# A change to a kernel

A Trainium2 kernel in raw Bass. Each change is traced through the code before it is run; then its result is given, and at the end why.

## The inputs

From the reference program:

~~~python
D_MODEL = 1024
BATCH = 1
SEQ = 512
DEPTH = 4
CHUNK = 64
N_MIXERS = 3
RMS_EPS = 1e-6
ROPE_THETA = 500000.0
NEG_INF = -1e30
D_FF = 4 * D_MODEL
MLA_HEADS = 8
MLA_NOPE = 128
MLA_ROPE = 64
MLA_V = 128
MLA_Q_LORA = 384
MLA_KV_LORA = 256
Q_BLOCK = 128
LRU_WIDTH = D_MODEL
LRU_BLOCKS = 8
LRU_BLOCK = LRU_WIDTH // LRU_BLOCKS
CONV_WIDTH = 4
LRU_C = 8.0
SWA_Q_HEADS = 16
SWA_KV_HEADS = 4
SWA_HEAD_DIM = D_MODEL // SWA_Q_HEADS
SWA_ROT_DIM = SWA_HEAD_DIM // 4
SWA_WINDOW = 128
SWA_WIN_CHUNKS = SWA_WINDOW // CHUNK
N_MLA_LAYERS = (DEPTH + 2) // 3
N_LRU_LAYERS = (DEPTH + 1) // 3
N_SWA_LAYERS = DEPTH // 3
kernel_name = 'hybrid_mla_rglru_swa_chunk_causal'
~~~

The reference program's inputs, by name, type and shape:

~~~text
x: float32 [1, 512, 1024]
positions: int32 [1, 512]
norm_mix: float32 [4, 1024]
norm_mlp: float32 [4, 1024]
norm_final: float32 [1024]
mla_w_in: float32 [2, 1024, 704]
mla_q_norm: float32 [2, 384]
mla_kv_norm: float32 [2, 256]
mla_w_uq: float32 [2, 384, 1536]
mla_w_ukv: float32 [2, 256, 2048]
mla_w_o: float32 [2, 1024, 1024]
lru_w_in: float32 [1, 1024, 2048]
lru_conv_w: float32 [1, 4, 1024]
lru_conv_b: float32 [1, 1024]
lru_w_rgate: float32 [1, 8, 128, 128]
lru_b_rgate: float32 [1, 1024]
lru_w_igate: float32 [1, 8, 128, 128]
lru_b_igate: float32 [1, 1024]
lru_lambda: float32 [1, 1024]
lru_w_out: float32 [1, 1024, 1024]
swa_w_in: float32 [1, 1024, 1536]
swa_b_in: float32 [1, 1536]
swa_sinks: float32 [1, 16]
swa_w_o: float32 [1, 1024, 1024]
swa_b_o: float32 [1, 1024]
mlp_w1: float32 [4, 1024, 4096]
mlp_w2: float32 [4, 4096, 1024]
~~~

## The kernel

This version passes the check below. Parts that the changes do not touch are left out, as marked.

~~~python
from contextlib import ExitStack
import numpy as np
import concourse.bass as bass
from concourse import mybir
ALU = mybir.AluOpType
ACT = mybir.ActivationFunctionType
AX = mybir.AxisListType
F32 = mybir.dt.float32
F32R = mybir.dt.float32r
I32 = mybir.dt.int32
P = 128
D = 1024
T = 512
KC = D // P
# ... lines 15 to 36 left out
PAIR = 2 * T
# ... lines 38 to 40 left out
BLOCK = 2 * T
# ... lines 42 to 80 left out
def turn_parts():
# ... lines 82 to 84 left out
    for bits in (14, 26, 38, 50):
        unit = 1 << (200 - bits)
        part = (left + unit // 2) // unit
        parts.append(part / (1 << bits))
# ... lines 89 to 94 left out
class Operand:
    def __init__(self, role, raw, others=(), made=None):
        self.role, self.raw, self.others, self.made = role, raw, others, made
def weight_plan():
    raws, ops, raw_starts = [], [], []
    sums = 0
    phase = 0
    def plain(u):
        raw = Raw(u, phase)
        raws.append(raw)
        ops.append(Operand("tail" if u[0] == "mla_in_tail" else "plain", raw))
        raw.freed = len(ops)
# ... lines 107 to 110 left out
    def seven(i, at):
        nonlocal sums
        a, q, e, b = (Raw(("w1_block", i, half, at + n, BLOCK), phase, True)
                      for half, n in ((0, 0), (0, HALF), (1, HALF), (1, 0)))
        raws.extend((a, q, e, b))
        ops.append(Operand("A11", a, (q,)))
# ... lines 117 to 125 stand in the diff
        sums += 4
    def mlp(i):
        for s in range(SLICES):
            for g in range(2):
                if s == g == 0:
# ... lines 131 to 156 left out
    for phase, (kind, i) in enumerate(PHASES):
        raw_starts.append(len(raws))
        {"mla": lambda: mla(i), "lru": lru, "swa": swa, "mlp": lambda: mlp(i), "final": lambda: None}[kind]()
    raw_starts.append(len(raws))
# ... lines 161 to 164 left out
        raw.after = free_at[raw.slot]
# ... lines 166 to 168 left out
    return raws, ops, raw_starts
EXTRA = 2
# ... lines 171 to 176 left out
    def add(self, name, k=1):
        self.n[name] = self.n.get(name, 0) + k
    def now(self, name):
        return self.n.get(name, 0)
def need(eng, sem, value):
    if not isinstance(value, int) or value > 0:
        eng.wait_ge(sem, value)
def trunk(nc, A):
    raws, ops, raw_starts = weight_plan()
    with ExitStack() as ctx:
# ... lines 187 to 190 left out
        psum = ctx.enter_context(nc.psum_tensor("psum", [P, 4 * PAIR], F32))
# ... lines 192 to 195 left out
        u_hi = sb("u_hi", [P, KC * T], F32R)
        with nc.sbuf_tensor("u_lo_f32", [P, KC * T], F32) as u_lo_f32:
            pass
        u_lo = sb("u_lo", [P, KC * T], F32R)
# ... lines 200 to 223 left out
        def chunk(t, k, n=1):
            return t[:, k * T:(k + n) * T]
# ... lines 226 to 232 left out
        mlp_m = cut(("turned", 6 * BLOCK), ("relu", 2 * PAIR), ("tables", 1792 + T), ("raw", EXTRA * BLOCK))
        assert 8 * BLOCK + T + 1792 + EXTRA * BLOCK <= ARENA
        c11, c21, c12, c22 = (chunk(mlp_m["relu"], n) for n in range(4))
        first_tokens, other_tokens = chunk(mlp_m["relu"], 0, 2), chunk(mlp_m["relu"], 2, 2)
# ... lines 237 to 240 left out
        T4 = H12
        def block_chunk(t, k):
            half = t[:, k // 4 * 2 * BLOCK:(k // 4 + 1) * 2 * BLOCK]
            return half.rearrange("p (j k t) -> p k j t", j=2, k=4)[:, k % 4]
        first_half, other_half = u_hi_f32[:, 2 * BLOCK:4 * BLOCK], u_lo_f32[:, 2 * BLOCK:4 * BLOCK]
        def of_tokens(half, j):
            return half.rearrange("p (k j t) -> p j k t", j=2, t=HALF)[:, j]
# ... lines 248 to 253 stand in the diff
            if raw.slot < SLOTS:
                return w_raw[:, raw.slot * UNIT:raw.slot * UNIT + raw.unit[-1]]
            at = raw.slot - SLOTS
            return mlp_m["raw"][:, at * BLOCK:(at + 1) * BLOCK]
# ... lines 258 to 294 left out
        def area(a):
            return psum[:, a * PAIR:(a + 1) * PAIR]
        def bank(a, b=0):
            return psum[:, a * PAIR + b * T:a * PAIR + (b + 1) * T]
# ... lines 299 to 314 left out
        turned_made = sem("turned_made")
        turned_hi_done = sem("turned_hi_done")
        turned_ready = sem("turned_ready")
        c_copied = sem("c_copied")
        c_added = sem("c_added")
# ... lines 320 to 322 left out
        psum_done = sem("psum_done")
        area_free = [sem(f"area_free{a}") for a in range(5)]
# ... lines 325 to 330 left out
        root_done = sem("root_done")
# ... lines 332 to 341 left out
        u_ready = sem("u_ready")
        x_ready = sem("x_ready")
# ... lines 344 to 352 left out
        vec_step = sem("vec_step")
# ... lines 354 to 397 left out
        UHI = [chunk(u_hi, k) for k in range(KC)]
        ULO = [chunk(u_lo, k) for k in range(KC)]
# ... lines 400 to 412 left out
        jobs = {"adds": 0}
# ... lines 414 to 420 left out
        def _(sp):
# ... lines 422 to 444 left out
            def load():
                raw = raws[c.now("raw")]
                u, landed = raw.unit, w_loaded[raw.slot]
                need(sp, w_ready, raw.after)
# ... lines 449 to 457 left out
                elif u[0] == "mla_uq":
# ... lines 459 to 505 left out
        def _(pe):
            c = Counts()
            def claim(a):
                need(pe, area_free[a], c.now(f"area{a}"))
# ... lines 510 to 581 left out
            def norm_sums(a, spare=0):
                def run():
                    if spare:
                        need(pe, area_free[a], c.now(f"area{a}"))
# ... lines 586 to 588 left out
                    c.add("sums")
                    pe.wait_ge(sums_hi_done, c.now("sums"))
                    nc.tensor.matmul(to, ones_r[:, :], ssq_hi[:, :], start=True, stop=False)
                    pe.wait_ge(sums_lo_done, c.now("sums"))
# ... lines 593 to 630 left out
            def units_of_u(kp):
                pe.wait_ge(u_ready, c.now("u_ready") + (2 if kp < 2 else 4))
            def down(g):
                square_group((0, 1) if g == 0 else (2, 3), UHI, ULO, units_of_u if g == 0 else anything)
                if g == 1:
                    c.add("u_ready", 4)
            def seven_products(g, layer):
                xy, own = (0, 1) if g == 0 else (2, 3)
                r = c.now("rounds")
                c.add("rounds")
                def group(to, tokens, begun):
                    next_unit_ready()
                    wh, wl = unit()
                    for m in range(2):
                        for k in range(4):
                            at = slice(k * HALF + m * P, k * HALF + (m + 1) * P)
                            kt = slice(k * HALF, (k + 1) * HALF)
                            mm = product(to[:, m * HALF:(m + 1) * HALF], (wh[:, at], wl[:, at]),
                                         (tokens[0][:, kt], tokens[1][:, kt]), not begun and m == k == 0,
                                         m == 1 and k == 3, skip=True)
                    mm.then_inc(unit_done, 1)
                    c.add("tensor_unit")
                claim(xy)
                group(bank(xy, 0), H11, False)
                claim(own)
                jobs["round", r] = c.now(f"area{xy}"), c.now(f"area{own}")
                pe.wait_ge(turned_ready, 4 * layer + 2)
                group(bank(own, 0), T3, False)
                pe.wait_ge(c_copied, 3 * r + 1)
                pe.wait_ge(turned_ready, 4 * layer + 3)
                group(bank(xy, 0), T2, True)
                group(bank(xy, 1), H21, False)
                pe.wait_ge(c_copied, 3 * r + 2)
                group(bank(xy, 0), T1, True)
                pe.wait_ge(c_copied, 3 * r + 3)
                pe.wait_ge(turned_ready, 4 * layer + 4)
                group(bank(own, 0), T4, True)
                pe.wait_ge(c_added, 2 * r + 2)
                group(bank(xy, 0), H22, True)
            def mlp(layer, last):
                square_group((0, 1), BLOCK_HI, BLOCK_LO, h_chunks, {3: norm_sums(3, 1)}, blocks=True)
                c.add("h", 8)
                for s in range(SLICES):
                    if s:
                        seven_products(0, layer)
                    seven_products(1, layer)
# ... lines 677 to 686 left out
            def turn_x(b):
# ... lines 688 to 690 left out
                if b == 0:
                    pe.wait_ge(x_ready, 4 * (SLICES * sum(k == "mlp" for k, _ in PHASES) - 1))
# ... lines 693 to 695 left out
            def down_by_rows():
                claim(0)
                for kp in range(4):
# ... lines 699 to 701 left out
                    elif kp == 3:
# ... lines 703 to 731 left out
                c.add("u_ready", 4)
                jobs["last u"] = c.now("u_ready")
# ... lines 734 to 736 left out
            def mla(j):
# ... lines 738 to 740 left out
                for kq in range(2):
                    next_unit_ready()
                    wh, wl = (w.rearrange("p (a n) -> p a n", n=256) for w in unit())
                    for kk in range(4):
                        k = 4 * kq + kk
                        if k == KC - 1 and j == 0:
                            rotary_angles(0, 2)()
                            jobs["mla", j, "tables area"] = c.now("area2")
# ... lines 749 to 790 left out
                def latent_sums():
                    claim(3)
                    jobs["mla", j, "sums area"] = c.now("area3")
# ... lines 794 to 800 left out
                    summed("sums")
# ... lines 802 to 835 left out
                def scores(i):
# ... lines 837 to 867 left out
                    jobs["mla", j, "scores areas", i] = c.now("area2"), c.now("area3")
# ... lines 869 to 890 left out
                def weighted(i):
                    pe.wait_ge(area_free[2], c.now("area2"))
# ... lines 893 to 976 left out
                jobs["mla", j, "before out"] |= {name: c.now(name) for name in ("psum_done", "area2", "area3", "area4")}
# ... lines 978 to 980 left out
            def lru():
# ... lines 982 to 985 left out
                jobs["xb", 3], jobs["xb", 2] = c.now("area3"), c.now("area2")
# ... lines 987 to 994 left out
                def gates_and_input(g):
# ... lines 996 to 1001 left out
                    jobs["gate", g] = c.now("area2"), c.now("area3")
# ... lines 1003 to 1006 left out
                for g, kp in LRU_OUT:
                    pe.wait_ge(u_ready, c.now("u_ready") + kp + 1)
# ... lines 1009 to 1023 left out
                c.add("u_ready", 4)
            def swa():
# ... lines 1026 to 1085 left out
                def transposes(i):
# ... lines 1087 to 1096 left out
                    jobs["swa", "turned area", i] = c.now("area2")
                def weighted(i):
                    pe.wait_ge(area_free[2], jobs["swa", "turned area", i])
# ... lines 1100 to 1166 left out
                jobs["swa", "before out"] |= {name: c.now(name) for name in ("psum_done", "area2", "area3", "area4")}
# ... lines 1168 to 1174 left out
            for n, (kind, i) in enumerate(PHASES):
                if kind == "mla":
                    mla(i)
                elif kind == "mlp":
                    mlp(i, last=n + 2 == len(PHASES))
                elif kind == "lru":
                    lru()
                elif kind == "swa":
                    swa()
                passed.append(dict(c.n))
        @block.vector
        def _(dve):
            c = Counts()
            def link(ins):
                ins.then_inc(vec_step, 1)
                c.add("vec_step")
                dve.wait_ge(vec_step, c.now("vec_step"))
            def free(ins, a):
                ins.then_inc(area_free[a], 1)
                c.add(f"area{a}")
            def exact(t):
                return t.bitcast(F32)
            def split(n):
                for _ in range(n):
                    if c.now("unit") == len(ops):
                        return
                    op = ops[c.now("unit")]
                    tile = raw_tile(op.raw)
                    at = c.now("unit") % SLOTS * UNIT
                    to = slice(at, at + op.raw.unit[-1])
                    dve.wait_ge(w_hi_done, c.now("unit") + 1)
                    if op.role == "tail":
                        raw, high, low = (w.rearrange("p (a n) -> p a n", a=4) for w in (tile, w_hi[:, to], w_lo[:, to]))
                        nc.vector.tensor_tensor(low[:, :, 0:P], raw[:, :, 0:P], exact(high[:, :, 0:P]), ALU.subtract)
                        ropes = slice(P, P + ROPE)
                        ins = nc.vector.tensor_tensor(high[:, :, P + ROPE:], raw[:, :, ropes],
                                                      exact(high[:, :, ropes]), ALU.subtract)
                    else:
                        ins = nc.vector.tensor_tensor(w_lo[:, to], tile, exact(w_hi[:, to]), ALU.subtract)
                    ins.then_inc(w_ready, 1)
                    c.add("unit")
                    if op.role == "A11":
                        a21, = op.others
                        dve.wait_ge(w_loaded[a21.slot], a21.landed)
                        nc.vector.tensor_tensor(tile, tile, raw_tile(a21), ALU.add).then_inc(sums_made, 1)
                    elif op.role == "A11+A21":
                        a22, _ = op.others
                        dve.wait_ge(w_loaded[a22.slot], a22.landed)
                        nc.vector.tensor_tensor(tile, tile, raw_tile(a22), ALU.add).then_inc(sums_made, 1)
                    elif op.role == "A11+A21+A22":
# ... lines 1225 to 1231 stand in the diff
                c.add("psum_done")
                dve.wait_ge(psum_done, c.now("psum_done"))
            def units_passed(n):
                c.add("tensor_unit", n)
                dve.wait_ge(unit_done, c.now("tensor_unit"))
            def prepare(p, gain, blocks=False):
                for k in (2 * p, 2 * p + 1):
# ... lines 1239 to 1243 left out
                    nc.vector.scalar_tensor_tensor(out=low, in0=rows, scalar=col(*gain(k)),
                                                   in1=exact(high), op0=ALU.mult, op1=ALU.subtract
# ... lines 1246 to 1251 left out
            def root_ready():
                c.add("root")
                dve.wait_ge(root_done, c.now("root"))
            def sums_lo():
                c.add("sums")
                dve.wait_ge(sums_hi_done, c.now("sums"))
                nc.vector.tensor_tensor(ssq_lo, ssq[:, :], exact(ssq_hi), ALU.subtract).then_inc(sums_lo_done, 1)
            def norm_rows():
                sum_ready()
                root_ready()
                free(nc.vector.tensor_scalar(var[:, :], bank(2), 1.0 / D, EPS, ALU.mult, ALU.add), 2)
                link(nc.vector.reciprocal(root[:, :], root[:, :]))
                newton(rstd[:, :], root[:, :], var[:, :], rstd2[:, :])
            def norm_var():
# ... lines 1266 to 1272 stand in the diff
            def by_tokens(to, row):
                dve.wait_ge(const_loaded, 32)
                blocks = var[:, :].rearrange("p (b n) -> p b n", b=QB)
                link(nc.vector.tensor_tensor(blocks, row[:, :].rearrange("p (b n) -> p b n", b=QB),
                                             ident.unsqueeze(1).to_broadcast([P, QB, P]), ALU.mult))
# ... lines 1278 to 1282 left out
            def diagonal(to, t, ready):
                nc.vector.tensor_tensor(to[:, :].rearrange("p (b n) -> p b n", b=QB),
                                        ident.unsqueeze(1).to_broadcast([P, QB, P]),
                                        exact(t).unsqueeze(2).to_broadcast([P, QB, P]), ALU.mult).then_inc(ready, 1)
            def norm_columns(out, a, n, inner=False, scale=1.0, spread=True):
                sum_ready()
                if inner:
                    free(nc.vector.scalar_tensor_tensor(out=var4, in0=bank(a)[:, 0:QB], scalar=1.0 / n, in1=rstd2_4,
                                                        op0=ALU.mult, op1=ALU.mult), a)
                else:
                    free(nc.vector.tensor_scalar(var4, bank(a)[:, 0:QB], 1.0 / n, None, ALU.mult), a)
                dve.wait_ge(area_free[a], c.now(f"area{a}"))
                nc.vector.tensor_scalar(var4, var4, EPS, None, ALU.add).then_inc(var_ready, 1)
                root_ready()
# ... lines 1297 to 1304 left out
                link(nc.vector.tensor_tensor(scales_lo, out, exact(scales_hi), ALU.subtract))
                diagonal(diag_lo, scales_lo, diag_lo_ready)
                if not inner:
                    link(nc.vector.tensor_tensor(rstd2_4, rstd4, rstd4, ALU.mult))
            def spread_in(to, a=2):
                sum_ready()
                free(nc.vector.tensor_copy(to, bank(a)), a)
                dve.wait_ge(area_free[a], c.now(f"area{a}"))
# ... lines 1313 to 1325 stand in the diff
                    if q == 0:
                        sum_ready()
                    else:
                        units_passed(4)
                    free(nc.vector.tensor_tensor(two(other_tokens), two(area(a)), twice(rstd2[:, :]), ALU.mult), a)
                    dve.wait_ge(area_free[a], c.now(f"area{a}"))
                    nc.vector.tensor_tensor(chunk(x, 2 * a, 2), chunk(x, 2 * a, 2), other_tokens, ALU.add
                                            ).then_inc(x_ready, 1)
                    dve.wait_ge(x_ready, jobs["adds"] + 1)
                    jobs["adds"] += 1
            def add_rows(g, b):
                if g == 1:
                    dve.wait_ge(last_bank, b + 1)
                elif b == 0:
                    sum_ready()
                elif b == 2:
# ... lines 1342 to 1347 left out
            def rows_down():
# ... lines 1349 to 1356 left out
                dve.wait_ge(x_ready, 4 * (SLICES * sum(k == "mlp" for k, _ in PHASES) - 1))
                dve.wait_ge(u_ready, jobs["last u"])
# ... lines 1359 to 1367 left out
            def turned_lo(to, source):
                c.add("turned_hi")
                dve.wait_ge(turned_hi_done, c.now("turned_hi"))
                nc.vector.tensor_tensor(by_chunk(to[1]), source, exact(by_chunk(to[0])), ALU.subtract
                                        ).then_inc(turned_ready, 1)
            def product_passed():
                c.add("tensor_unit")
                dve.wait_ge(unit_done, c.now("tensor_unit"))
            def u_lo_of(g, j):
                c.add("u_hi")
                dve.wait_ge(u_hi_done, c.now("u_hi"))
                block = (first_tokens, other_tokens)[j]
                nc.vector.tensor_tensor(tokens_of(u_lo, g, j), by_chunk(block), exact(tokens_of(u_hi, g, j)),
                                        ALU.subtract).then_inc(u_ready, 1)
            def seven_products(g):
                xy, own = (0, 1) if g == 0 else (2, 3)
                r = c.now("rounds")
# ... lines 1385 to 1396 stand in the diff
                dve.wait_ge(c_copied, 3 * r + 1)
                nc.vector.tensor_tensor(c11, bank(xy, 1), c11, ALU.add).then_inc(c_added, 1)
                split(1)
                product_passed()
                dve.wait_ge(c_copied, 3 * r + 3)
                nc.vector.tensor_tensor(c22, c22, bank(xy, 0), ALU.subtract).then_inc(c_added, 1)
                split(1)
                product_passed()
                free(nc.vector.tensor_tensor(c21, bank(own, 0), c21, ALU.subtract), own)
                split(1)
                u_lo_of(g, 0)
# ... lines 1408 to 1413 stand in the diff
                nc.vector.tensor_tensor(b11, b11, b12, ALU.subtract).then_inc(turned_made, 1)
                sums_lo()
                c.add("gained", 4)
                dve.wait_ge(gained_done, c.now("gained"))
                nc.vector.tensor_tensor(b12, b12, b22, ALU.subtract).then_inc(turned_made, 1)
                split(1)
                turned_lo(T1, b11)
                turned_lo(T3, b12)
                nc.vector.scalar_tensor_tensor(out=b11, in0=b11, scalar=-1.0, in1=b22, op0=ALU.mult,
                                               op1=ALU.subtract).then_inc(turned_made, 1)
# ... lines 1424 to 1441 stand in the diff
                    if s + 1 == SLICES:
                        break
                    split(4)
                    add_scaled(0)
                    split(4)
# ... lines 1447 to 1456 left out
            def add_product(gain, bias=None, units=(4, 4)):
                for g in range(2):
                    for q in range(2):
# ... lines 1460 to 1464 left out
                        if bias is None:
                            free(nc.vector.tensor_tensor(chunk(x, 2 * a, 2), chunk(x, 2 * a, 2), area(a), ALU.add), a)
                        else:
# ... lines 1468 to 1472 left out
                            free(add, a)
# ... lines 1474 to 1476 left out
            def rotate(rows, swapped, a, scratch, wide=False):
                f = two if wide else (lambda t: t)
                tab = (lambda t: twice(t[:, :])) if wide else (lambda t: t[:, :])
                free(nc.vector.tensor_tensor(f(scratch), f(swapped), tab(sin), ALU.mult), a)
# ... lines 1481 to 1488 left out
            def head_lo(o_hi, o_lo):
# ... lines 1490 to 1492 left out
                free(nc.vector.tensor_tensor(o_lo, bank(3, 1), exact(o_hi), ALU.subtract), 4)
            def mla(j, gain):
# ... lines 1495 to 1505 left out
                def lo(t, a, b):
                    g = col("q_norm", 3 * j + t) if t < 3 else col("kv_norm", 2 * j + t - 3)
                    c.add("u_hi")
                    dve.wait_ge(u_hi_done, c.now("u_hi"))
                    return nc.vector.scalar_tensor_tensor(out=ULO[t], in0=bank(a, b), scalar=g, in1=exact(UHI[t]),
                                                          op0=ALU.mult, op1=ALU.subtract)
                c.add("psum_done")
                c.add("tensor_unit", 4)
                for t in range(4):
                    ins = lo(t, t // 2, t % 2)
                    if t % 2:
                        free(ins, t // 2)
# ... lines 1518 to 1523 left out
                free(nc.vector.tensor_tensor(k_raw, bank(3, 1), rope, ALU.add), 3)
# ... lines 1525 to 1530 left out
                def query_lo(n):
# ... lines 1532 to 1534 left out
                    nc.vector.tensor_tensor(chunk(q_lo, at, 2), area(0), exact(chunk(q_hi, at, 2)), ALU.subtract
# ... lines 1536 to 1545 left out
                def key_rope_lo():
                    c.add("rope_hi")
                    dve.wait_ge(rope_hi_done, c.now("rope_hi"))
                    nc.vector.tensor_tensor(ROPE_KLO, k_raw, exact(ROPE_KHI), ALU.subtract)
                def latent_scales():
                    done("sums")
# ... lines 1552 to 1555 left out
                    dve.wait_ge(area_free[3], jobs["mla", j, "sums area"])
                    nc.vector.tensor_scalar(var8, var8, EPS, None, ALU.add).then_inc(var_ready, 1)
                    root_ready()
# ... lines 1559 to 1562 left out
                    nc.vector.tensor_tensor(scales_lo, token_scale, exact(scales_hi), ALU.subtract
# ... lines 1564 to 1575 left out
                def query_rope_lo(n):
# ... lines 1577 to 1580 left out
                    nc.vector.tensor_tensor(ROPE_Q[s][down, :], q_raw[up, :], exact(ROPE_Q[s][up, :]), ALU.subtract)
                    nc.vector.tensor_tensor(ROPE_Q[s + 1][up, :], q_raw[down, :], exact(ROPE_Q[s + 1][down, :]),
                                            ALU.subtract).then_inc(ropes_ready, 1)
# ... lines 1584 to 1587 left out
                def key_lo(n):
# ... lines 1589 to 1591 left out
                    nc.vector.tensor_tensor(chunk(h_lo, at, 2), k_wide, exact(chunk(h_hi, at, 2)), ALU.subtract
# ... lines 1593 to 1694 left out
            def lru(gain):
# ... lines 1696 to 1703 left out
                def fill_pads(g):
                    for k in range(4 * g, 4 * g + 4):
                        if k == 0:
                            sum_ready()
                        elif k == 2:
                            units_passed(4)
                        elif k == 4:
                            dve.wait_ge(xc_done, 4)
                            sum_ready()
                        elif k == 6:
                            units_passed(4)
                        a = (0, 1, 3, 2)[k // 2]
                        ins = nc.vector.tensor_tensor(pads[k % 4][:, 3:], bank(a, k % 2), rstd[:, :], ALU.mult)
                        if k % 2:
                            free(ins, a)
                    dve.wait_ge(area_free[a], c.now(f"area{a}"))
                def conv(k):
                    pad, out = pads[k % 4], chunk(m["xc"], k)
                    dve.wait_ge(tap_done, k + 1)
                    for w in range(1, 4):
                        ins = nc.vector.scalar_tensor_tensor(out=out, in0=pad[:, w:w + T], scalar=col("conv_w", 8 * w + k),
# ... lines 1725 to 1728 left out
                def gate_in(g, q):
# ... lines 1730 to 1733 left out
                    free(nc.vector.tensor_tensor(two(gate[2 * g + q]), two(area(2 + q)),
                                                 twice(rstd[:, :]), ALU.mult), 2 + q)
                def decay(k):
                    r, i, t = rit[k % 4]
                    dve.wait_ge(decay_in, k + 1)
                    ins = nc.vector.scalar_tensor_tensor(out=r, in0=r, scalar=1.0, in1=t, op0=ALU.add, op1=ALU.mult)
# ... lines 1740 to 1761 left out
                def y_lo(p):
                    c.add("u_hi")
                    dve.wait_ge(u_hi_done, c.now("u_hi"))
                    nc.vector.tensor_tensor(chunk(u_lo, 2 * p, 2), gate[p],
                                            exact(chunk(u_hi, 2 * p, 2)), ALU.subtract).then_inc(u_ready, 1)
# ... lines 1767 to 1815 left out
            def swa(gain):
# ... lines 1817 to 1845 left out
                free(nc.vector.tensor_tensor(two(kraw), two(area(0)), twice(rstd[:, :]), ALU.mult), 0)
                dve.wait_ge(extra_loaded, 32)
                for t in range(QB):
                    ins = nc.vector.scalar_tensor_tensor(out=m["v"][:, t * 256:(t + 1) * 256],
# ... lines 1850 to 1852 left out
                free(ins, 1)
# ... lines 1854 to 1913 left out
            def final():
                for b in range(QB):
# ... lines 1916 to 1921 left out
                    root_ready()
# ... lines 1923 to 1932 left out
            def first_lo(k):
# ... lines 1934 to 1936 left out
                nc.vector.scalar_tensor_tensor(out=LO[k], in0=chunk(x, k), scalar=col(*gains(-1)(k)),
                                               in1=exact(HI[k]), op0=ALU.mult, op1=ALU.subtract).then_inc(h_ready, 1)
# ... lines 1939 to 1950 left out
            nc.vector.tensor_tensor(w_lo[:, 0:T], w_raw[:, 0:T], exact(w_hi[:, 0:T]), ALU.subtract
# ... lines 1952 to 1954 left out
            nc.vector.tensor_tensor(w_lo[:, T:PAIR], w_raw[:, T:PAIR], exact(w_hi[:, T:PAIR]), ALU.subtract
# ... lines 1956 to 1962 left out
            for n, (kind, i) in enumerate(PHASES):
# ... lines 1964 to 1967 left out
                for name in ("psum_done", "tensor_unit", "area0", "area1", "area2", "area3", "area4"):
                    assert c.now(name) == passed[n].get(name, 0), (kind, i, name, c.now(name), passed[n])
        @block.scalar
        def _(act):
# ... lines 1972 to 1977 left out
            nc.scalar.activation(ones_r[:, :], ones[:, :], ACT.Copy).then_inc(ones_rounded, 1)
            act.wait_ge(cols_loaded, 16)
            def link(ins):
                ins.then_inc(act_step, 1)
                c.add("act_step")
                act.wait_ge(act_step, c.now("act_step"))
            def split(n):
                for _ in range(n):
                    if c.now("unit") == len(ops):
                        return
                    op = ops[c.now("unit")]
                    at = c.now("unit") % SLOTS * UNIT
                    to = slice(at, at + op.raw.unit[-1])
                    if op.made is None:
                        act.wait_ge(w_loaded[op.raw.slot], op.raw.landed)
                    else:
                        act.wait_ge(sums_made, op.made)
                    need(act, unit_done, c.now("unit") + 1 - SLOTS)
                    nc.scalar.activation(w_hi[:, to], raw_tile(op.raw), ACT.Copy).then_inc(w_hi_done, 1)
                    c.add("unit")
# ... lines 1998 to 2003 left out
            def gained(k, gain, blocks=False):
                to, rows = (BLOCK_HI[k], two(chunk(x, k))) if blocks else (HI[k], chunk(x, k))
                nc.scalar.activation(to, rows, ACT.Copy, scale=col(*gain(k))).then_inc(h_hi_done, 1)
# ... lines 2007 to 2026 left out
            def sums_hi():
                act.wait_ge(squares_added, c.now("squares_added"))
                nc.scalar.activation(ssq_hi, ssq[:, :], ACT.Copy).then_inc(sums_hi_done, 1)
            def norm_root(sums=bank(2)):
                sum_ready()
                nc.scalar.activation(root[:, :], sums, ACT.Sqrt, bias=eps_col, scale=1.0 / D).then_inc(root_done, 1)
# ... lines 2033 to 2036 left out
                nc.scalar.activation(root4, var4, ACT.Sqrt).then_inc(root_done, 1)
            def spread_passed():
                c.add("psum_done")
            def relu_of(q):
                if q == 0:
# ... lines 2042 to 2052 stand in the diff
                c.add("tensor_unit", 4)
                c.add("x_ready", 2)
            def rows_down():
                def x_rows(b):
                    act.wait_ge(x_turned, b + 1)
                    nc.scalar.activation(rows[b], area(2 + b % 2), ACT.Copy).then_inc(area_free[2 + b % 2], 1)
# ... lines 2059 to 2074 left out
            def turned_hi(to, source):
                c.add("turned")
                act.wait_ge(turned_made, c.now("turned"))
                nc.scalar.activation(by_chunk(to[0]), source, ACT.Copy).then_inc(turned_hi_done, 1)
            def product_passed():
                c.add("tensor_unit")
                act.wait_ge(unit_done, c.now("tensor_unit"))
            def u_hi_of(g, j):
                block = (first_tokens, other_tokens)[j]
                link(nc.scalar.activation(block, block, ACT.Square))
                nc.scalar.activation(tokens_of(u_hi, g, j), by_chunk(block), ACT.Copy).then_inc(u_hi_done, 1)
            def seven_products(g):
                xy, own = (0, 1) if g == 0 else (2, 3)
                r = c.now("rounds")
                c.add("rounds")
                product_passed()
# ... lines 2091 to 2103 stand in the diff
                product_passed()
                nc.scalar.activation(c21, bank(xy, 0), ACT.Copy).then_inc(c_copied, 1)
                act.wait_ge(u_ready, c.now("u_ready"))
                need(act, x_ready, c.now("x_ready"))
                nc.scalar.activation(c22, bank(own, 0), ACT.Copy).then_inc(c_copied, 1)
                split(1)
                c.add("tensor_unit", 3)
                split(2)
                act.wait_ge(c_added, 2 * r + 2)
                link(nc.scalar.activation(c22, c22, ACT.Relu))
                split(1)
                act.wait_ge(area_free[own], jobs["round", r][1])
                link(nc.scalar.activation(first_tokens, first_tokens, ACT.Relu))
                u_hi_of(g, 0)
                product_passed()
# ... lines 2119 to 2124 stand in the diff
                    half = first_half if k < 4 else other_half
                    nc.scalar.activation(chunk(half, k % 4), chunk(x, k), ACT.Copy, scale=col(*gains(n)(k))
                                         ).then_inc(gained_done, 1)
            def mlp(n, gain):
                if PHASES[n - 1][0] != "mla":
# ... lines 2130 to 2135 left out
                split(1)
                turned_hi(T1, b11)
                turned_hi(T3, b12)
                split(1)
                turned_hi(T2, b11)
# ... lines 2141 to 2152 stand in the diff
                    split(4)
                    down_passed()
                    split(4)
                    down_passed()
                if not gain:
# ... lines 2158 to 2160 left out
                for g in range(2):
                    down_passed()
                    def ready(p):
                        act.wait_ge(x_ready, c.now("x_ready") - 1 + p % 2)
# ... lines 2165 to 2191 left out
            def head_hi(o_hi):
                sum_ready()
                nc.scalar.activation(o_hi, bank(3, 1), ACT.Copy).then_inc(o_hi_done, 1)
            def mla(n, j, gain):
                if j:
                    sums_hi()
                    split(2)
                    norm_root()
# ... lines 2200 to 2206 left out
                for t in range(5):
# ... lines 2208 to 2217 left out
                    nc.scalar.activation(UHI[t], source, ACT.Copy, scale=g).then_inc(u_hi_done, 1)
                nc.scalar.activation(mla_m["rope"][0:ROPE, :], bank(3, 1)[ROPE:P, :], ACT.Copy)
                nc.scalar.activation(mla_m["rope"][ROPE:P, :], bank(3, 1)[0:ROPE, :], ACT.Copy).then_inc(rows_turned, 1)
# ... lines 2221 to 2225 left out
                def query_hi(n):
                    done("nope", n)
                    nc.scalar.activation(chunk(q_hi, 2 * (n % 2), 2), area(0), ACT.Copy).then_inc(q_hi_done, 1)
                def query_raw(n):
                    done("rope", n)
                    need(act, ropes_ready, PAIRS * j + n)
                    nc.scalar.activation(q_raw, bank(1), ACT.Copy).then_inc(area_free[1], 1)
# ... lines 2233 to 2235 left out
                def key_scales():
                    done("scales")
                    nc.scalar.activation(mla_m["rkv"], bank(3), ACT.Copy).then_inc(area_free[3], 1)
                def key_rope_hi():
                    rope_ready()
                    nc.scalar.activation(ROPE_KHI, k_raw, ACT.Copy).then_inc(rope_hi_done, 1)
                def query_rope_hi(n):
# ... lines 2243 to 2245 left out
                    nc.scalar.activation(ROPE_Q[s][up, :], q_raw[up, :], ACT.Copy)
                    nc.scalar.activation(ROPE_Q[s + 1][down, :], q_raw[down, :], ACT.Copy).then_inc(rope_hi_done, 1)
                def key_hi(n):
                    act.wait_ge(area_free[0], jobs["mla", j, "keys area", n])
                    nc.scalar.activation(chunk(h_hi, 2 * (n % 2), 2), k_wide, ACT.Copy).then_inc(k_hi_done, 1)
# ... lines 2251 to 2254 left out
                def values(n, a=1):
                    done("values", n)
                    for t in range(QB):
                        at = t * T + n % 2 * 256
                        ins = nc.scalar.activation(mla_m["v"][:, at:at + 256], area(a)[:, t * 256:(t + 1) * 256],
                                                   ACT.Copy, scale=token_scale[:, t:t + 1])
# ... lines 2261 to 2274 left out
                def turned(i):
                    done("transposes", i, 3)
                    nc.scalar.activation(mla_m["pt"][:, 896:ATT], area(3)[:, 0:384], ACT.Copy).then_inc(area_free[3], 1)
                    done("transposes", i, 2)
                    nc.scalar.activation(mla_m["pt"][:, 0:896], area(2)[:, 0:896], ACT.Copy).then_inc(area_free[2], 1)
                def out_hi(i):
                    done("weighted", i)
                    nc.scalar.activation(OHI[i], bank(3, 1), ACT.Copy).then_inc(o_hi_done, 1)
# ... lines 2283 to 2288 left out
                for b in range(QB):
                    ins = nc.scalar.activation(diag_lo[:, b * P:(b + 1) * P], ident, ACT.Copy,
# ... lines 2291 to 2301 left out
                turned(0)
# ... lines 2303 to 2309 left out
                turned(1)
# ... lines 2311 to 2314 left out
                turned(2)
# ... lines 2316 to 2322 left out
                turned(3)
# ... lines 2324 to 2327 left out
                turned(4)
# ... lines 2329 to 2334 left out
                turned(5)
# ... lines 2336 to 2339 left out
                turned(6)
# ... lines 2341 to 2344 left out
                turned(7)
# ... lines 2346 to 2352 left out
            def lru(n, gain):
# ... lines 2354 to 2359 left out
                norm_root()
# ... lines 2361 to 2401 left out
                def y_hi(p):
                    act.wait_ge(y_done, p + 1)
                    nc.scalar.activation(chunk(u_hi, 2 * p, 2), gate[p], ACT.Copy
# ... lines 2405 to 2453 left out
                c.add("u_ready", 4)
                split(4)
                after_mixer(n, gain)
            def swa(n, gain):
# ... lines 2458 to 2460 left out
                norm_root()
# ... lines 2462 to 2489 left out
                def out_hi(i):
                    done("weighted", i)
                    nc.scalar.activation(UHI[i], bank(3, 1), ACT.Copy).then_inc(o_hi_done, 1)
# ... lines 2493 to 2499 left out
                nc.scalar.activation(m["v_back"][CHUNK:P, :], m["v"][0:CHUNK, :], ACT.Copy)
                query_bias(0)
                nc.scalar.activation(m["v_back"][0:CHUNK, 256:], m["v"][CHUNK:P, 0:3 * 256], ACT.Copy)
                query_bias(1)
                act.wait_ge(k_rotated, 1)
                for g in range(SW_G):
                    ins = nc.scalar.activation(chunk(m["kd"], g)[64:P, :],
                                               chunk(m["p"], g // 2)[64 * (g % 2):64 * (g % 2) + 64, :], ACT.Copy)
                ins.then_inc(k_copied, 1)
                query_bias(2)
                for i in range(KC):
# ... lines 2511 to 2514 left out
                    for half in range(2):
                        done("transposes", i, half)
                        ins = nc.scalar.activation(m["pt"][:, half * T:(half + 1) * T], bank(2, half), ACT.Copy)
# ... lines 2518 to 2531 left out
            nc.scalar.activation(w_hi[:, T:PAIR], w_raw[:, T:PAIR], ACT.Copy).then_inc(w_hi_done, 1)
# ... lines 2533 to 2541 left out
            for n, (kind, i) in enumerate(PHASES):
                if kind == "final":
                    for b in range(QB):
# ... lines 2545 to 2551 left out
                        nc.scalar.activation(to, to, ACT.Copy, scale=rstd4[:, b:b + 1]).then_inc(out_act, 1)
# ... lines 2553 to 2555 left out
                for name in ("psum_done", "tensor_unit"):
                    assert c.now(name) == passed[n].get(name, 0), (kind, i, name, c.now(name), passed[n])
        @block.gpsimd
        def _(pool):
            c = Counts()
            g = nc.gpsimd
            def link(ins):
                ins.then_inc(pool_step, 1)
                c.add("step")
                pool.wait_ge(pool_step, c.now("step"))
# ... lines 2566 to 2579 left out
            def angles(kind, first=False):
# ... lines 2581 to 2584 left out
                def whole_off(t):
                    link(g.tensor_scalar(n, t, 1.0, ROUND, ALU.mult, ALU.add))
                    link(g.tensor_scalar(n, n, 1.0, -ROUND, ALU.mult, ALU.add))
                    link(g.tensor_tensor(t, t, n, ALU.subtract))
# ... lines 2589 to 2596 left out
                link(g.tensor_tensor(rest, head, ang, ALU.subtract))
                link(g.tensor_tensor(head, head, rest, ALU.subtract))
                link(g.tensor_tensor(rest, ang, head, ALU.subtract))
# ... lines 2600 to 2701 left out
~~~

## The check

Each version is built for the chip and then run in the instruction-level simulator with its race detector on. The run must end, and the outputs must be finite and agree with the reference within bounds. A version can fail by a data race, a semaphore race, a deadlock, NaN or inf, wrong values, a read of memory that it has not written, or a refusal by the build. The simulator fills memory that was never written with NaN and refuses most reads of bytes that still belong to an earlier tile.

## Change 1, to the kernel above

~~~diff
--- before.py
+++ after.py
@@ -117,9 +117,9 @@
         ops.append(Operand("A11+A21", a, (e, q), made=sums + 1))
         ops.append(Operand("A11+A21+A22", a, (e, q), made=sums + 2))
         ops.append(Operand("A12", b))
-        ops.append(Operand("A21+A22", q, (b, a), made=sums + 3))
+        ops.append(Operand("A21+A22", q, made=sums + 3))
         q.freed = len(ops)
-        ops.append(Operand("A22", e))
+        ops.append(Operand("A22", e, (b, a)))
         e.freed = len(ops)
         ops.append(Operand("A11+A12+A21+A22", b, made=sums + 4))
         a.freed = b.freed = len(ops)
@@ -248,6 +248,7 @@
         b11, b12, b21, b22 = (of_tokens(half, j) for half in (first_half, other_half) for j in range(2))
         def by_chunk(t):
             return t.rearrange("p (k t) -> p k t", t=HALF)
+        first_squares_at = by_chunk(first_tokens), b12
         def tokens_of(t, g, j):
             return of_tokens(t[:, g * 2 * BLOCK:(g + 1) * 2 * BLOCK], j)
         def raw_tile(raw):
@@ -1225,7 +1226,7 @@
                         a22, a21 = op.others
                         nc.vector.tensor_tensor(raw_tile(a21), raw_tile(a21), raw_tile(a22), ALU.add
                                                 ).then_inc(sums_made, 1)
-                    elif op.role == "A21+A22":
+                    elif op.role == "A22":
                         b, a = op.others
                         nc.vector.tensor_tensor(raw_tile(b), raw_tile(b), raw_tile(a), ALU.add).then_inc(sums_made, 1)
             def sum_ready():
@@ -1266,7 +1267,6 @@
                 sum_ready()
                 link(nc.vector.tensor_scalar(var[:, :], bank(3, 1), 1.0 / D, EPS, ALU.mult, ALU.add))
             def norm_scale():
-                root_ready()
                 link(nc.vector.reciprocal(root[:, :], root[:, :]))
                 newton(rstd[:, :], root[:, :], var[:, :], rstd2[:, :])
                 link(nc.vector.tensor_tensor(rstd2[:, :], rstd[:, :], rstd[:, :], ALU.mult))
@@ -1313,13 +1313,13 @@
             def squares_of(q):
                 c.add(f"area{q}")
                 dve.wait_ge(area_free[q], c.now(f"area{q}"))
-                r = chunk(mlp_m["relu"], 2 * q, 2)
+                r = first_squares_at[q]
                 nc.vector.tensor_tensor(r, r, r, ALU.mult).then_inc(squared, 1)
             def low_of_squares(q):
                 c.add("u_hi")
                 dve.wait_ge(u_hi_done, c.now("u_hi"))
-                nc.vector.tensor_tensor(chunk(u_lo, 2 * q, 2), chunk(mlp_m["relu"], 2 * q, 2),
-                                        exact(chunk(u_hi, 2 * q, 2)), ALU.subtract).then_inc(u_ready, 1)
+                nc.vector.tensor_tensor(by_chunk(chunk(u_lo, 2 * q, 2)), first_squares_at[q],
+                                        exact(by_chunk(chunk(u_hi, 2 * q, 2))), ALU.subtract).then_inc(u_ready, 1)
             def add_scaled(g):
                 for q in range(2):
                     a = 2 * g + q
@@ -1385,12 +1385,8 @@
                 c.add("rounds")
                 c.add("tensor_unit", 3)
                 split(1)
-                if r % 7 == 0:
-                    nc.vector.tensor_tensor(b21, b21, b11, ALU.add).then_inc(turned_made, 1)
-                split(1)
-                if r % 7 == 0:
-                    turned_lo(T4, b21)
-                elif g == 1:
+                split(1)
+                if g == 1:
                     u_lo_of(0, 1)
                 split(1)
                 product_passed()
@@ -1408,6 +1404,34 @@
                 c.add("tensor_unit")
                 split(1)
                 c.add(f"area{xy}")
+            def first_round(r):
+                c.add("rounds")
+                c.add("tensor_unit", 3)
+                split(2)
+                nc.vector.tensor_tensor(b21, b21, b11, ALU.add).then_inc(turned_made, 1)
+                split(1)
+                turned_lo(T4, b21)
+                product_passed()
+                dve.wait_ge(c_copied, 3 * r + 1)
+                nc.vector.tensor_tensor(c11, bank(2, 1), c11, ALU.add).then_inc(c_added, 1)
+                split(1)
+                product_passed()
+                dve.wait_ge(c_copied, 3 * r + 3)
+                nc.vector.tensor_tensor(c22, c22, bank(2, 0), ALU.subtract).then_inc(c_added, 1)
+                root_ready()
+                norm_var()
+                c.add("psum_done")
+                product_passed()
+                free(nc.vector.tensor_tensor(c21, bank(3, 0), c21, ALU.subtract), 3)
+                squares_of(1)
+                split(1)
+                low_of_squares(1)
+                split(1)
+                u_lo_of(1, 0)
+                split(1)
+                c.add("tensor_unit")
+                split(1)
+                c.add("area2")
             def mlp(gain):
                 c.add("gained", 4)
                 dve.wait_ge(gained_done, c.now("gained"))
@@ -1424,18 +1448,15 @@
                 split(1)
                 turned_lo(T2, b11)
                 squares_of(0)
-                norm_var()
+                split(1)
                 low_of_squares(0)
-                split(1)
-                squares_of(1)
-                split(1)
-                low_of_squares(1)
-                c.add("psum_done")
                 c.add("tensor_unit", 4)
                 for s in range(SLICES):
                     if s:
                         seven_products(0)
-                    seven_products(1)
+                        seven_products(1)
+                    else:
+                        first_round(c.now("rounds"))
                     u_lo_of(1, 1)
                     if s == 0:
                         norm_scale()
@@ -2042,11 +2063,11 @@
                     act.wait_ge(psum_done, c.now("psum_done") + 2)
                 else:
                     units_passed(4)
-                nc.scalar.activation(chunk(mlp_m["relu"], 2 * q, 2), area(q), ACT.Relu).then_inc(area_free[q], 1)
+                nc.scalar.activation(first_squares_at[q], by_chunk(area(q)), ACT.Relu).then_inc(area_free[q], 1)
             def high_of_squares(q):
                 c.add("squared")
                 act.wait_ge(squared, c.now("squared"))
-                nc.scalar.activation(chunk(u_hi, 2 * q, 2), chunk(mlp_m["relu"], 2 * q, 2), ACT.Copy
+                nc.scalar.activation(by_chunk(chunk(u_hi, 2 * q, 2)), first_squares_at[q], ACT.Copy
                                      ).then_inc(u_hi_done, 1)
             def down_passed():
                 c.add("psum_done")
@@ -2091,13 +2112,7 @@
                 act.wait_ge(u_ready, c.now("u_ready") - 1)
                 nc.scalar.activation(c11, bank(xy, 0), ACT.Copy).then_inc(c_copied, 1)
                 split(1)
-                if r % 7 == 0:
-                    norm_root(bank(3, 1))
-                    c.add("psum_done")
-                    high_of_squares(1)
-                    split(1)
-                    turned_hi(T4, b21)
-                elif g == 1:
+                if g == 1:
                     u_hi_of(0, 1)
                 split(1)
                 product_passed()
@@ -2119,6 +2134,38 @@
                 nc.scalar.activation(c12, bank(xy, 0), ACT.Relu).then_inc(area_free[xy], 1)
                 split(1)
                 act.wait_ge(area_free[xy], jobs["round", r][0])
+                c.add("u_ready", 2)
+            def first_round(r):
+                c.add("rounds")
+                product_passed()
+                act.wait_ge(u_ready, c.now("u_ready") - 1)
+                nc.scalar.activation(c11, bank(2, 0), ACT.Copy).then_inc(c_copied, 1)
+                split(2)
+                product_passed()
+                product_passed()
+                nc.scalar.activation(c21, bank(2, 0), ACT.Copy).then_inc(c_copied, 1)
+                split(1)
+                turned_hi(T4, b21)
+                need(act, x_ready, c.now("x_ready"))
+                nc.scalar.activation(c22, bank(3, 0), ACT.Copy).then_inc(c_copied, 1)
+                c.add("tensor_unit", 3)
+                split(1)
+                norm_root(bank(3, 1))
+                c.add("psum_done")
+                act.wait_ge(c_added, 2 * r + 2)
+                link(nc.scalar.activation(c22, c22, ACT.Relu))
+                split(1)
+                high_of_squares(1)
+                act.wait_ge(area_free[3], jobs["round", r][1])
+                split(1)
+                link(nc.scalar.activation(first_tokens, first_tokens, ACT.Relu))
+                act.wait_ge(u_ready, c.now("u_ready"))
+                u_hi_of(1, 0)
+                split(1)
+                product_passed()
+                nc.scalar.activation(c12, bank(2, 0), ACT.Relu).then_inc(area_free[2], 1)
+                split(1)
+                act.wait_ge(area_free[2], jobs["round", r][0])
                 c.add("u_ready", 2)
             def half_gained(n, ks):
                 for k in ks:
@@ -2141,12 +2188,15 @@
                 relu_of(0)
                 split(1)
                 high_of_squares(0)
+                act.wait_ge(turned_ready, 4 * (c.now("turned") // 4) + 2)
                 relu_of(1)
                 c.add("u_ready", 2)
                 for s in range(SLICES):
                     if s:
                         seven_products(0)
-                    seven_products(1)
+                        seven_products(1)
+                    else:
+                        first_round(c.now("rounds"))
                     u_hi_of(1, 1)
                     if s + 1 == SLICES:
                         break
~~~

### Trace

1. The hunks, in order.
 - Plan: `others=(b, a)` moves from role "A21+A22" to "A22".
 - Views: new `first_squares_at = by_chunk(first_tokens), b12`.
 - DVE `split`: `b += a` (fourth `sums_made`) moves to role "A22".
 - `norm_scale` loses `root_ready()`.
 - `squares_of`, `low_of_squares`, `relu_of`, `high_of_squares` use the new views, so q=1 moves from relu chunks 2-3 to b12.
 - DVE and ACT `seven_products` lose the `r % 7 == 0` branch.
 - New `first_round` on DVE and ACT covers areas 2 and 3, T4, the square root, the q=1 squares and `u_*_of(1, 0)`.
 - DVE `mlp` loses `norm_var` and q=1 before the rounds; ACT `mlp` gains a `turned_ready` wait before `relu_of(1)`.

2. The weight sums. The seven operands, ops 0 to 6, are A11, A11+A21, A11+A21+A22, A12, A21+A22, A22, total. Is `b += a` still ready for op 6, whose `made=sums + 4`? Sum 3 comes at DVE op 2 and sum 4 now at DVE op 5, so the order 1, 2, 3, 4 holds on one engine. The last write of `a` (sum 2) precedes ACT's op 2, and DVE waits `w_hi_done` for that op. Raw b was read by ACT's op 3, also covered by `w_hi_done`. `a.freed = b.freed` comes after op 6; e is freed after op 5, and `b += a` does not touch e. The cost is that ACT's op 6 needs DVE's op 5. That is checked in step 6.

3. Shapes. With T=512 and HALF=256, `by_chunk(area(1))` is [P,4,256]. `of_tokens` on 2048 columns gives k=4, j=2, t=256, so b12 is [P,4,256]. `by_chunk(chunk(u_hi, 2, 2))` matches. b12 lies in u_hi columns 2048-4095, while the q=1 targets are columns 1024-2047 of u_hi and u_lo: no overlap. Each DVE instruction takes at most one PSUM input, and ACT reads PSUM as fp32, which the Trainium skill on PSUM allows.

4. Is b12 dead when `relu_of(1)` writes it? Its readers are `turned_hi(T3, b12)` on ACT and `turned_lo(T3, b12)` on DVE. ACT's `turned` count is 4l+3 there (T1, T3, T2), so the wait is for `turned_ready` 4l+2, reached by T1 then T3. The later DVE operations use b11, b22 and b21 only. DVE reaches T3 before it waits on any relu, so no cycle starts here.
 Who overwrites b12 next? `tokens_of(u_hi, 1, 1)` is the same bytes, written by `u_hi_of(1, 1)` after ACT's `act.wait_ge(u_ready, c.now("u_ready"))`. That value is base+2, which `low_of_squares(1)` gives. Closed.
 `u_hi_of(1, 0)` writes b11's bytes: DVE's `b21 + b11` is ordered by `turned_made`, which `turned_hi(T4)` awaited, and `turned_lo(T2)` precedes low 0. `u_lo_of(1, 0)` writes b21's bytes after `turned_lo(T4)`, which itself awaited `turned_hi_done`; DVE's own read of b21 there is covered by DVE's wait for unit 6, since PE waits for `turned_ready` before its T4 product.

5. The relu buffer. c11 and c21 hold the q=0 squares. ACT writes c11 after `u_ready` base+1, which is low 0; c21 follows. c22 no longer holds q=1 squares, so the dropped full `u_ready` wait before it is not needed for them; `need(act, x_ready, ...)` stays for the earlier adds. `relu(first_tokens)` follows `area_free[3]`, which c21's subtraction gives, and c11's addition is covered by `c_added`.

6. Split counts. Old DVE: 4 in the prologue plus 7, total 11. New: 3 plus 2+1+1+1+1+1+1=8, total 11. ACT: old 3 visible plus 8; new first round 2+1+1+1+1+1+1=8. PE's first stretch is 4 plus 7 units, also 11. Do the interleavings close a cycle? Number the first-round splits i (ACT) and j (DVE); j needs i, and i may need j-1.
 - ACT i=1,2 after c11; DVE j=1,2, then the b21 add, then j=3. ACT i=3 precedes `turned_hi(T4)`, and needs at most j=2.
 - ACT i=4 needs at most j=3, which follows only the b21 add. This also meets the moved sum 4.
 - DVE j=4 needs i=4, already before `norm_root`. ACT i=5 follows `c_added` 2r+2, which DVE gives after j=4.
 - DVE `squares_of(1)` precedes j=5; ACT i=5 precedes `high_of_squares(1)`.
 - ACT i=6 precedes the `u_ready` wait; DVE low 1 precedes j=6. i=7 follows `u_hi_of(1, 0)`, and j=7 follows `u_lo_of`. i=8 follows unit 7.
 The prologue also closes: DVE's third split waits for ACT's third, which follows only relu 0 and DVE's second.
 PE needs units 4, 5 and 6 while DVE has made 3 and 4 first-round splits. With the lead one below its steady value L, that asks L+2>=4 and L+3>=6, so L>=3. SLOTS is on a left-out line; the earlier rounds' pacing gives no sign of a smaller lead, but this is a remaining uncertainty.

7. PE against the two new routines. PE: H11 to bank(2,0); T3 to bank(3,0); after `c_copied` 3r+1, T2 to bank(2,0) and H21 to bank(2,1); after 3r+2, T1; after 3r+3 and T4 ready, bank(3,0); after `c_added` 2r+2, H22. ACT's three `product_passed` cover c21's bank(2,0) and c22's bank(3,0). DVE's unit 4 wait covers bank(2,1), unit 5 covers bank(2,0), unit 6 covers bank(3,0). T4 needs only `turned_hi` before c22 and `turned_lo` afterwards, neither depending on PE's unit 6.

8. The norm. bank(3,1) holds the sums. May ACT and DVE read it together? The skill's PSUM page counts two engine reads of one bank as a collision. ACT's `norm_root(bank(3, 1))` raises `root_done`; DVE's `root_ready()` stands before `norm_var()`, so they are serial. Of area 3, PE writes only bank(3,0) in the round, another 2 KiB bank. DVE links `norm_var`, then frees area 3 with c21, so the next claimant comes after both reads. The removed `root_ready` in `norm_scale` is thus made earlier on the same queue, once. ACT does not need DVE between c22 and `norm_root`.

9. Counters. `psum_done` still grows by 2 in each engine; `area1` is added in `squares_of(1)`, `area2` and `area3` once. DVE tensor_unit: 4+3+1+1+1+1=11; ACT adds 7 in the round (1+1+1+3+1). `u_ready` increments keep the order low 0, low 1, (1,0), (1,1), so PE's thresholds 2 and 4 mean the same data. The visible loops call `first_round` only at s=0, once per 7 rounds.

10. The riskiest new access is `relu_of(1)` into b12, closed by `act.wait_ge(turned_ready, 4 * (c.now("turned") // 4) + 2)`; next is the bank(3,1) pair, closed by `root_ready()` before `norm_var()`. No fault follows from the printed lines. The forecast is a pass, with the hidden slot count the main doubt.

Verdict before the run: it passes the check (chance of passing: 85 in 100).

### Result

The version passed the check. It also gave the right result on a Trainium2 chip.

## Why change 1 passed

A near version failed with a data race:

~~~text
PsumBankConflict: PSUM bank conflict (core 0): DVE READ(psum) and the earlier Activation READ(psum) both use PSUM bank 7, partitions 0-31, and nothing orders them: the earlier instruction is Activation instruction #205 and engine DVE is only synchronized with Activation instructions through #204.
Prior Instruction I-17217 : ACT Activation wait:S[psum_done]>=57 out=[dt.float32@root_set:[[512, 128], [1, 512]]] in=[dt.float32@psum_set+3584:[[4096, 128], [1, 512]], dt.float32@small_set+96:[[152, 128], [1, 1]], 0.0009765625, 0] func=ActivationFunctionType.Sqrt  update:S[root_done]++1
[cut]
~~~

From that version to this one:

~~~diff
--- before.py
+++ after.py
@@ -1419,6 +1419,6 @@
                 dve.wait_ge(c_copied, 3 * r + 3)
                 nc.vector.tensor_tensor(c22, c22, bank(2, 0), ALU.subtract).then_inc(c_added, 1)
+                root_ready()
                 norm_var()
-                root_ready()
                 c.add("psum_done")
                 product_passed()
@@ -1429,4 +1429,5 @@
                 split(1)
                 u_lo_of(1, 0)
+                split(1)
                 c.add("tensor_unit")
                 split(1)
@@ -2161,4 +2162,5 @@
                 act.wait_ge(u_ready, c.now("u_ready"))
                 u_hi_of(1, 0)
+                split(1)
                 product_passed()
                 nc.scalar.activation(c12, bank(2, 0), ACT.Relu).then_inc(area_free[2], 1)
~~~

Moving `norm_var()` was the weakest place. It reads `bank(3, 1)` on DVE, while ACT's `norm_root(bank(3, 1))` reads the same bank. Both wait for `psum_done`, which orders each after PE but not against the other. Before the change, DVE ran `norm_var` ahead of `low_of_squares(0)`, and ACT reached `norm_root` after `act.wait_ge(u_ready, c.now("u_ready") - 1)`, so the reads were serial. In `first_round` that order is gone; now `root_ready()`, a wait on `root_done`, stands before `norm_var()`, and ACT raises `root_done` with its square root.

The near version had `norm_var()` first and `root_ready()` after. Its message fits that pair: the earlier read is the `func=ActivationFunctionType.Sqrt` at `psum_set+3584`, which is 7 × 512, so bank 7, area 3 half 1; the later one is a DVE read that "nothing orders". The DVE op itself is not printed, but `norm_var()` is the only DVE read of `bank(3, 1)` in `first_round`, and in the near version it stood ahead of the wait on `root_done`. The near version also lacked one `split(1)` on each engine; the message does not involve them, and their effect alone is not run.

The deciding rule is that any two engines on one PSUM bank and quadrant at once collide, reads included. The message states it as a bank conflict, and the Trainium skill's PSUM page measured it on trn2.

The trace in hindsight. Step 8 decided it: it named the pair on `bank(3,1)` and the wait that makes them serial. One claim there is too wide: "ACT does not need DVE between c22 and `norm_root`". A `split(1)` stands between them, and it can wait on `sums_made`, which only DVE raises; step 6 had it right with "needs at most j=3", so no cycle follows. Step 10 ranked `relu_of(1)` into b12 above the bank pair, while the near version broke at the pair. The split counts of 11, the `tensor_unit` counts of 11 and 7 and the b12 columns recount correctly. Step 6 rested on the left-out value of `SLOTS`; the pass settles that doubt for this build.

To carry over. When a PSUM read moves to another point in its engine's queue, check what now orders it against another engine's read of the same bank; a shared wait on the producing matmul does not order the two readers.
